# A change to a kernel

A Trainium2 kernel in raw Bass for eight cores. Each change is traced through the code before it is run; then its result is given, and at the end why.

## The inputs

From the reference program:

~~~python
D_MODEL = 1024
BATCH = 1
SEQ = 1024
DEPTH = 1
DEC_BATCH = 1
DEC_SEQ = 64
PAST_LEN = 1024
CHUNK = 64
HEAD_DIM = 64
N_HEADS = (D_MODEL // 2) // HEAD_DIM
ATT_DIM = N_HEADS * HEAD_DIM
CONV_DIM = D_MODEL // 2
CONV_W = 3
MIX_DIM = ATT_DIM + CONV_DIM
IN_DIM = 4 * ATT_DIM + N_HEADS + 4 * CONV_DIM
SPLIT_POINTS = (ATT_DIM, 2 * ATT_DIM, 3 * ATT_DIM, 4 * ATT_DIM, 4 * ATT_DIM + N_HEADS,
                4 * ATT_DIM + N_HEADS + CONV_DIM, 4 * ATT_DIM + N_HEADS + 2 * CONV_DIM,
                4 * ATT_DIM + N_HEADS + 3 * CONV_DIM)
Q_BLOCK = 128
ATTN_SCALE = HEAD_DIM ** -0.5
EPS = 1e-6
NEG = -1e30
kernel_name = "fox_shortconv_parallel_hybrid_step"
_drawn_inputs = setup_inputs
def setup_inputs(seed: int = 0) -> dict:
    key = jax.random.key(seed)
    ks = jax.random.split(key, 16)
    f32 = jnp.float32
    x_prompt = jax.random.normal(ks[0], (BATCH, SEQ, D_MODEL), f32)
    x_sample = jax.random.normal(ks[1], (DEC_BATCH, DEC_SEQ, D_MODEL), f32)
    cache_k = jax.random.normal(ks[2], (DEPTH, DEC_BATCH, PAST_LEN, N_HEADS, HEAD_DIM), f32)
    cache_v = jax.random.normal(ks[3], (DEPTH, DEC_BATCH, PAST_LEN, N_HEADS, HEAD_DIM), f32)
    cache_logf = jax.nn.log_sigmoid(3.0 + jax.random.normal(ks[4], (DEPTH, DEC_BATCH, PAST_LEN, N_HEADS), f32))
    state_conv = 0.5 * jax.random.normal(ks[5], (DEPTH, DEC_BATCH, CONV_W - 1, CONV_DIM), f32)
    norm_g = 1.0 + 0.01 * jax.random.normal(ks[6], (DEPTH, D_MODEL), f32)
    w_in = jax.random.normal(ks[7], (DEPTH, D_MODEL, IN_DIM), f32) * D_MODEL ** -0.5
    b_f = jax.random.uniform(ks[8], (DEPTH, N_HEADS), f32, minval=1.0, maxval=6.0)
    q_norm_g = 1.0 + 0.01 * jax.random.normal(ks[9], (DEPTH, HEAD_DIM), f32)
    k_norm_g = 1.0 + 0.01 * jax.random.normal(ks[10], (DEPTH, HEAD_DIM), f32)
    conv_w = jax.random.normal(ks[11], (DEPTH, CONV_W, CONV_DIM), f32) * CONV_W ** -0.5
    att_out_g = 1.0 + 0.01 * jax.random.normal(ks[12], (DEPTH, ATT_DIM), f32)
    conv_out_g = 1.0 + 0.01 * jax.random.normal(ks[13], (DEPTH, CONV_DIM), f32)
    w_out = jax.random.normal(ks[14], (DEPTH, MIX_DIM, D_MODEL), f32) * (0.5 * MIX_DIM ** -0.5)
    return {"x_prompt": x_prompt, "x_sample": x_sample, "cache_k": cache_k, "cache_v": cache_v,
            "cache_logf": cache_logf, "state_conv": state_conv, "norm_g": norm_g, "w_in": w_in,
            "b_f": b_f, "q_norm_g": q_norm_g, "k_norm_g": k_norm_g, "conv_w": conv_w,
            "att_out_g": att_out_g, "conv_out_g": conv_out_g, "w_out": w_out}
def setup_inputs(seed=0):
    import zlib
    import numpy as np
    out = dict(_drawn_inputs(seed))
    spreads = {}
    factors = {'cache_logf': 27.115,
     'state_conv': 9.285,
     'norm_g': 3.817,
     'q_norm_g': 8.0,
     'k_norm_g': 5.107,
     'att_out_g': 64.0,
     'conv_out_g': 64.0}
    for name, (base, spread) in spreads.items():
        noise = np.random.default_rng([zlib.crc32(name.encode()), seed]).standard_normal(out[name].shape)
        drawn = base * np.exp(spread * noise) if base else spread * noise
        out[name] = __import__('jax').numpy.asarray(drawn.astype(out[name].dtype))
    for name, factor in factors.items():
        out[name] = (out[name] * factor).astype(out[name].dtype)
    return out
~~~

## The kernel

This version passes the check below. Parts that the changes do not touch are left out, as marked.

~~~python
from contextlib import ExitStack
import concourse.bass as bass
from concourse import mybir
ALU = mybir.AluOpType
ACT = mybir.ActivationFunctionType
AX = mybir.AxisListType.X
F32 = mybir.dt.float32
F32R = mybir.dt.float32r
BF16 = mybir.dt.bfloat16
NCORES = 8
P = 128
DM = 1024
KD = DM // P
NH = 8
HD = 64
AD = NH * HD
CD = 512
CJ = CD // P
SEQ = 1024
NS = 64
QS = NS // NCORES
PAST = 1024
PB = SEQ // P
OWN = PB - 1
NT = PB + 1
NEW = PB
NB = 2 * PB + 1
EPS = 1e-6
HALO = 2
OC = HALO + P + HALO + QS
YC = OC - HALO
S0 = P + HALO
KVF = 2 * AD + NH
CHUNKS = [(0, 320), (320, 640), (640, KVF)]
K_A, K_B = 320, 192
V_B = 128
V_C = AD - V_B
NOWN = 24
KINDS = [("q", j) for j in range(CJ)] + [(k, j) for j in range(CJ) for k in "ChB"] + [("g", j) for j in range(CJ)] + [
    ("a", j) for j in range(CJ)]
NOUT = DM // P
OUT_ITEMS = [("z", 0), ("z", 1), ("z", 2), ("z", 3), ("a", 0), ("a", 1), ("a", 2), ("a", 3)]
SMALL = {}
# ... lines 44 to 46 left out
NSMALL = sum(n for _, n in SMALL.values())
TILES = [0, 1, PB] + list(range(2, PB))
XK = 2
W_FIRST = CHUNKS[0][1]
HALVES = [(slice(0, HD), slice(HD, P)), (slice(HD, P), slice(0, HD))]
WARM = 12
RAW = 3
SLOTS = RAW + 4
def build(nc, x_tiles, x_sample_t, x_rows, x_sample_rows, x_own, w_kvf, w_blocks, small, squares, masks, cached_kt, cached_v,
          cached_lf, y_t, k_own, v_own, lf_own, k_new, v_new, lf_new, last_u):
    ctx = ExitStack()
    with ctx:
        LIMIT = 229368
        def region(first, end=LIMIT):
            spot = [first]
            def put(name, shape, dt):
                size = 2 if dt == BF16 else 4
                for n in shape[1:]:
                    size *= n
                t = nc.alloc_sbuf_tensor_at(name, shape, dt, offset=spot[0])
                spot[0] += (size + 31) // 32 * 32
                assert spot[0] <= end, (name, spot[0], end)
                return t
            return put, spot
        put, spot = region(16512)
        squares_f = put("squares_f", [P, 2 * P], F32)
        ident, upto_f = squares_f[:, 0:P], squares_f[:, P:2 * P]
        ident_b = put("ident_b", [P, P], BF16)
        future_b = put("future_b", [P, P], BF16)
        mask_s_b = put("mask_s_b", [NS, NS], BF16)
        ones_f = put("ones_f", [P, P], F32)
        head_ones = put("head_ones", [P, P], F32)
        sel_s = put("sel_s", [2 * NH, NS], F32R)
        eps_c = put("eps_c", [P, 1], F32)
        warm = put("warm", [P, 1], F32)
        small_f = put("small_f", [P, NSMALL], F32)
        gx, gq, gk, gk_row, ga_g, gc_g, tap, past, b_bc, vis, bias = (small_f[:, c0:c0 + n] for c0, n in SMALL.values())
        tap = tap.rearrange("p (j n) -> p j n", j=CJ)
        past = past.rearrange("p (j n) -> p j n", j=CJ)
        gq_new = put("gq_new", [P, 1], F32)
        gq_prompt = put("gq_prompt", [P, 1], F32)
        u_last = put("u_last", [P, CJ, 4], F32)
# ... lines 89 to 109 left out
        q_f = scratch[:, 0:CJ * YC].rearrange("p (j n) -> p j n", j=CJ)
# ... lines 111 to 115 left out
        z_inv = put("z_inv", [P, YC], F32)
        conv_at = spot[0]
        z_sq = put("z_sq", [P, CJ, YC], F32)
        conv, _ = region(conv_at, spot[0])
        c_sb = conv("c_sb", [P, OC], F32)
        u_sb = conv("u_sb", [P, OC], F32)
        y_cv = conv("y_cv", [P, YC], F32)
        a_sq = region(conv_at, spot[0])[0]("a_sq", [P, CJ, YC], F32)
        qp_hi = put("qp_hi", [P, NH, P], F32R)
        qp_lo = put("qp_lo", [P, CJ, P], F32R)
        qs = put("qs", [P, CJ, NS], F32)
        kt = put("kt", [P, NH, SEQ], F32R)
        kt_new_at = spot[0]
        kt_new = put("kt_new", [P, CJ, NS], F32)
        masks_f = region(kt_new_at, spot[0])[0]("masks_f", [P, 2 * P], F32)
        v_at = spot[0]
        v_sb = put("v_sb", [P, NT, AD], F32)
        halves, _ = region(v_at + 5 * AD * 4, v_at + PB * AD * 4)
        s_part = halves("s_part", [NS, KVF - 2 * K_A], F32)
# ... lines 135 to 146 left out
        put, spot = region(first)
        w_hi = put("w_hi", [P, KD, KVF], F32R)
        w_lo = put("w_lo", [P, KD, KVF], F32R)
        xh = put("xh", [P, 2, KD * 2 * P], F32R)
        xr0 = put("xr0", [P, KD * P], F32)
        xt = put("xt", [P, DM], F32)
        k_out = k_sq
        put, spot = region(first)
        ckt = put("ckt", [P, CJ, PAST], F32)
        cv = put("cv", [P, PB, AD], F32)
        sel = put("sel", [2 * NH, NH, P], F32R)
        neg_ct = put("neg_ct", [2 * NH, NB * P], F32R)
        sums_at = spot[0]
        total = put("total", [P, NB, NH], F32)
        before = put("before", [P, NB, NH], F32)
        neg_c = put("neg_c", [P, NB, NH], F32)
        neg_c2 = put("neg_c2", [P, NB, NH, 2], F32)
        p_s = put("p_s", [NS, PAST + NS], F32)
        sums_end = spot[0]
        pt_s = put("pt_s", [P, NT, NS], F32)
        prob = put("prob", [P, 2, SEQ], F32)
# ... lines 168 to 173 left out
        put, _ = region(sums_at, sums_end)
        y_sum = put("y_sum", [P, 3, YC], F32)
        ps = ctx.enter_context(nc.psum_tensor("ps", [P, 8, 512], F32))
        sem = lambda name: ctx.enter_context(nc.semaphore(name))
# ... lines 178 to 194 left out
        consts_made = sem("consts_made")
        pads_made = sem("pads_made")
# ... lines 197 to 208 left out
        chunk_made = sem("chunk_made")
# ... lines 210 to 239 left out
        z_rooted = sem("z_rooted")
        gates_made = sem("gates_made")
        z_gated = sem("z_gated")
        f_step = sem("f_step")
        lf_made = sem("lf_made")
        sums_made = sem("sums_made")
        neg_c_made = sem("neg_c_made")
        sel_made = sem("sel_made")
        c_turned = sem("c_turned")
        c_taken_act = sem("c_taken_act")
        c_taken_dve = sem("c_taken_dve")
        scored = sem("scored")
        max_made = sem("max_made")
        exp_made = sem("exp_made")
        p_scaled = sem("p_scaled")
        p_turned = sem("p_turned")
        p_taken_dve = sem("p_taken_dve")
        p_taken_act = sem("p_taken_act")
        sample_den_made = sem("sample_den_made")
# ... lines 259 to 275 left out
        def rows(t):
            return P if t < PB else NS
        NEW_AT = TILES.index(PB)
        LAST = NT - 1
        def chunk_bank(p, c):
            return 3 + c if p == 1 else c
        CHUNK_ORDER = [(0, 1, 2)] * LAST + [(2, 0, 1)]
        def chunks_made(p, c):
            return 3 * p + CHUNK_ORDER[p].index(c) + 1
        def keys_turned(p):
            if p == NEW_AT:
                return kt_new_made, 1
            return kt_low_made, p + 1 if p < NEW_AT else p
        OWN_AT = {1: [0, 1], 2: [2], **{p: list(range(3 * p - 6, 3 * p - 3)) for p in range(3, LAST)}, LAST: list(range(18, NOWN))}
        def own_bank(b):
            return 6 + b if b < 2 else 3 + b % 2
        def slot(b):
            return (b + RAW) % SLOTS
        def block(b):
            i = slot(b)
            return w_raw[:, i, 0:KD * P] if i < RAW else ring[:, i - RAW, :]
        def out_block(branch, n):
            return NOWN + OUT_ITEMS.index((branch, n // 2))
        def block_ready(b):
            return block_loaded[slot(b)], 16 * ((b + RAW) // SLOTS + (slot(b) >= RAW))
        def block_used(b):
            if b < NOWN:
                return block_made, b + 1
            branch, m = OUT_ITEMS[b - NOWN]
            return (out_z_made if branch == "z" else out_a_made), 2 * m + 2
        def own_cols(kind):
            return slice(0, OC) if kind in "Ch" else slice(HALO, OC)
        def score_bank(i):
            return 0 if i % 2 else 3
        Z_BANKS = [2, 2, 2, 2, 3, 4, 2, 0]
        A_BANKS = [3, 4, 2, 0, 1, 5, 3, 4]
        def x_view(p):
            n = rows(TILES[p])
            return xh[:, p % 2, 0:KD * 2 * n].rearrange("p (k s n) -> p k s n", s=2, n=n)
        def x_raw(p):
            n = rows(TILES[p])
            return (xr1 if p == 1 else xr0)[:, 0:KD * n].rearrange("p (k n) -> p k n", n=n)
        C_GROUPS = [(8, 12, 2, False), (12, 16, 0, True), (16, 17, 1, False), (0, 4, 3, False), (4, 8, 4, True)]
        S_BANK = 5
        def c_taken(g):
            dve = C_GROUPS[g][3]
            return (c_taken_dve if dve else c_taken_act), sum(C_GROUPS[n][3] == dve for n in range(g + 1))
        program = ctx.enter_context(nc.Block())
        @program.sync
        def _(sp):
            def load_x(p):
                t = TILES[p]
                if p >= 2:
                    sp.wait_ge(x_low_made, p if p > 2 else 1)
                sp.dma_start(x_raw(p), x_tiles[t] if t < PB else x_sample_t).then_inc(x_loaded[p % 2], 16)
            def load_x_part(p, k0, k1, loaded):
                sp.dma_start(x_raw(p)[:, k0:k1, :], x_tiles[TILES[p]][:, k0:k1, :]).then_inc(loaded, 16)
            def load_xt(p):
                t = TILES[p]
                if p:
                    sp.wait_ge(x_squared, p)
                sp.dma_start(xt[0:rows(t), :], x_rows[t * P:(t + 1) * P, :] if t < PB else x_sample_rows).then_inc(xt_loaded, 16)
            def load_w(k):
                if k >= RAW:
                    sp.wait_ge(w_low_made, k - RAW + 1)
                sp.dma_start(w_raw[:, k % RAW, :], w_kvf[:, k, :]).then_inc(raw_loaded[k % RAW], 16)
            def load_block(b):
                i = slot(b)
                if b >= SLOTS:
                    sp.wait_ge(*block_used(b - SLOTS))
                elif i < RAW:
                    sp.wait_ge(w_low_made, KD)
                elif i == RAW + 1:
                    sp.wait_ge(x_low_made, 2)
                elif i > RAW + 1:
                    sp.wait_ge(own_normed, 1)
                sp.dma_start(block(b), w_blocks[b]).then_inc(block_loaded[i], 16)
# ... lines 353 to 363 left out
            sp.dma_start(squares_f[:, :], squares).then_inc(consts_loaded, 16)
            sp.dma_start(masks_f[:, :], masks).then_inc(consts_loaded, 16)
            load_w(5)
            load_xt(0)
# ... lines 368 to 373 left out
            load_xt(2)
            sp.dma_start(lf[:, NEW + 1:NB, :], cached_lf).then_inc(cache_lf_loaded, 16)
            load_block(2)
            for p in range(2, LAST):
# ... lines 378 to 387 left out
            for b in range(3 * LAST - 3, NOWN + 3):
                load_block(b)
            sp.wait_ge(chunk_made, 3 * NT)
            for half in (1, 0):
                cols = slice(half * 512, (half + 1) * 512)
# ... lines 393 to 418 left out
        def _(act):
            def x_high(p):
                act.wait_ge(x_loaded[p % 2], 16 * (p // 2 + 1))
                if p >= 2:
                    act.wait_ge(chunk_made, 3 * (p - 1))
                k0 = XK if p < 2 else 0
                act.copy(x_view(p)[:, k0:KD, 0, :], x_raw(p)[:, k0:KD, :]).then_inc(x_high_made, 1)
            def x_first(p):
                act.wait_ge(x_first_loaded[p], 16)
                act.copy(x_view(p)[:, 0:XK, 0, :], x_raw(p)[:, 0:XK, :]).then_inc(x_first_high, 1)
            def w_high(k, c0=0, c1=KVF):
                act.wait_ge(raw_loaded[k % RAW], 16 * (k // RAW + 1))
                act.activation(w_hi[:, k, c0:c1], w_raw[:, k % RAW, c0:c1], ACT.Copy, scale=gx[:, k:k + 1]).then_inc(
                    w_high_made if c1 == KVF else w_first_high, 1)
            def tok(p):
                t = TILES[p]
                r = rows(t)
                act.wait_ge(xt_loaded, 16 * (p + 1))
                act.activation(xt[0:r, :], xt[0:r, :], ACT.Square, accum_out=x_ss[0:r, t:t + 1]).then_inc(x_squared, 1)
                act.wait_ge(x_squared, p + 1)
                act.activation(x_rms[0:r, t:t + 1], x_ss[0:r, t:t + 1], ACT.Sqrt, scale=1.0 / DM, bias=eps_c[0:r, :]).then_inc(x_rooted, 1)
            def chunk_ready(p, c):
                if p == NEW_AT:
                    act.wait_ge(halves_added, c + 1)
                else:
                    act.wait_ge(chunk_made, chunks_made(p, c))
            def chunk_view(p, c):
                c0, c1 = CHUNKS[c]
                return s_whole[:, c0:c1] if p == NEW_AT else ps[:, chunk_bank(p, c), 0:c1 - c0]
            def square_a(p):
                r = rows(TILES[p])
                chunk_ready(p, 0)
                if p:
                    act.wait_ge(k_summed, p)
                act.activation(k_sq[0:r, 0:K_A], chunk_view(p, 0), ACT.Square)
            def square_b(p):
                t = TILES[p]
                r = rows(t)
                bank = chunk_view(p, 1)
                chunk_ready(p, 1)
                act.activation(k_sq[0:r, K_A:AD], bank[:, 0:K_B], ACT.Square).then_inc(k_squared, 1)
                act.wait_ge(x_inverted, p + 1)
                act.activation(v_sb[0:r, t, 0:V_B], bank[:, K_B:K_B + V_B], ACT.Copy, scale=x_inv[0:r, t:t + 1])
            def k_root(p):
                t = TILES[p]
                r = rows(t)
                act.wait_ge(k_summed, p + 1)
                act.wait_ge(x_inverted, p + 1)
                act.activation(k_rms[0:r, t, :], k_ss[0:r, t, :], ACT.Sqrt, scale=1.0 / HD, bias=k_eps[0:r, t:t + 1]).then_inc(k_rooted, 1)
            def take_vf(p):
                t = TILES[p]
                r = rows(t)
                bank = chunk_view(p, 2)
                chunk_ready(p, 2)
                act.wait_ge(x_inverted, p + 1)
                if t == NEW:
                    act.wait_ge(pads_made, 4)
                act.activation(v_sb[0:r, t, V_B:AD], bank[:, 0:V_C], ACT.Copy, scale=x_inv[0:r, t:t + 1])
                act.activation(fx[0:r, t, :], bank[:, V_C:V_C + NH], ACT.Copy, scale=x_inv[0:r, t:t + 1]).then_inc(vf_taken, 1)
            def take_halves(c):
                act.wait_ge(chunk_made, chunks_made(NEW_AT, c))
                c0, c1 = CHUNKS[c]
                if c:
                    act.wait_ge(halves_added, c)
                act.copy(s_part[:, 0:c1 - c0], ps[NS:P, chunk_bank(NEW_AT, c), 0:c1 - c0]).then_inc(halves_taken, 1)
            def kt_high(p):
                t = TILES[p]
                act.wait_ge(k_turned, p + 1)
                bank = ps[:, 5, :].rearrange("p (j n) -> p j n", j=CJ)
                if t < PB:
                    for odd, (r, _) in enumerate(HALVES):
                        ins = act.copy(kt[r, odd:NH:2, t * P:(t + 1) * P], bank[r])
                    ins.then_inc(kt_high_made, 1)
                else:
                    act.wait_ge(consts_made, 2)
                    act.copy(kt_new[:, :, :], bank[:, :, 0:NS]).then_inc(kt_new_made, 1)
            act.wait_ge(consts_made, 1)
            act.activation(warm[:, :], eps_c[:, :], ACT.Sqrt)
            act.wait_ge(small_loaded, 16)
# ... lines 498 to 537 left out
            for p in range(NEW_AT + 1, LAST):
# ... lines 539 to 553 left out
                if p == 3:
                    act.wait_ge(block_taken, CJ)
                    act.activation(q_sq, q_f, ACT.Square).then_inc(q_squared, 1)
                if p == 5:
                    act.wait_ge(q_scaled, 1)
                    for odd, (r, other) in enumerate(HALVES):
                        for to in (r, other):
                            ins = act.copy(qp_hi[to, odd:NH:2, :], q_f[r, :, 0:P])
                    ins.then_inc(q_high_made, 1)
                if p == LAST - 1:
                    act.wait_ge(block_taken, KINDS.index(("B", CJ - 1)) + 1)
# ... lines 565 to 577 left out
            kt_high(LAST)
            act.wait_ge(block_taken, NOWN)
            act.activation(ga[:, :, :], ga[:, :, :], ACT.Silu).then_inc(gates_made, 1)
            act.activation(gc[:, :, :], gc[:, :, :], ACT.Silu).then_inc(gates_made, 1)
            act.activation(warm[:, :], eps_c[:, :], ACT.Exp)
            def take_c(g):
                s0, s1, bank, dve = C_GROUPS[g]
                if not dve:
                    act.wait_ge(c_turned, g + 1)
                    act.copy(neg_ct[:, s0 * P:s1 * P], ps[0:2 * NH, bank, 0:(s1 - s0) * P]).then_inc(c_taken_act, 1)
            def soft_sample():
                act.wait_ge(max_made, 1)
                act.activation(p_s[:, :], ps[0:NS, S_BANK:S_BANK + 3, :].rearrange("p b n -> p (b n)")[:, 0:PAST + NS], ACT.Exp,
                               bias=neg_max[0:NS, NH:NH + 1], accum_out=den[0:NS, NH:NH + 1]).then_inc(exp_made, 1)
            def soft(i):
                act.wait_ge(max_made, i + 2)
                if i >= 2:
                    act.wait_ge(p_turned, 2 * i)
                s = score_bank(i)
                act.activation(prob[:, i % 2, :], ps[:, s:s + 2, :].rearrange("p b n -> p (b n)"), ACT.Exp,
                               bias=neg_max[:, i:i + 1], accum_out=den[:, i:i + 1]).then_inc(exp_made, 1)
            def p_second(i):
                act.wait_ge(p_turned, 2 * i + 4)
                if i >= 4:
                    act.wait_ge(weighed, i // 2 - 1)
                act.copy(pt[:, i // 2 % 2, CJ:PB, i % 2, :], ps[:, 6, :].rearrange("p (b n) -> p b n", n=P)).then_inc(p_taken_act, 1)
            def att_high(j):
                act.wait_ge(att_put, j + 1)
                act.activation(a_sq[:, j, :], att_t[:, j, :], ACT.Square).then_inc(a_squared, 1)
# ... lines 607 to 610 left out
            act.wait_ge(p_turned, 2)
            act.copy(pt_s[0:NS, NEW, :], ps[0:NS, 7, 0:NS]).then_inc(p_taken_act, 1)
            soft(1)
            p_second(0)
# ... lines 615 to 629 left out
            act.wait_ge(a_summed, 1)
            act.activation(a_inv[:, :], ps[:, 6, 0:YC], ACT.Sqrt, scale=1.0 / AD, bias=eps_c[:, :]).then_inc(a_rooted, 1)
        @program.gpsimd
        def _(pool):
            pool.memset(ones_f[:, :], 1.0).then_inc(pads_made, 1)
            pool.memset(qs[:, :, :], 0.0).then_inc(pads_made, 1)
            pool.memset(lf[:, NEW, :], 0.0).then_inc(pads_made, 1)
            pool.memset(fx[:, NEW, :], 0.0).then_inc(pads_made, 1)
            pool.memset(head_ones[:, :], 0.0).then_inc(pads_made, 1)
            pool.wait_ge(pads_made, 5)
            pool.memset(head_ones[0:HD, 0:HD], 1.0).then_inc(pads_made, 1)
            pool.memset(head_ones[HD:P, HD:P], 1.0).then_inc(pads_made, 1)
            pool.wait_ge(pads_made, 7)
            pool.wait_ge(own_squared, 1)
            for n, half in enumerate((CJ, 2, 1)):
                if n:
                    pool.wait_ge(own_folded, n)
                pool.tensor_tensor(own_sq[:, 0:half, :], own_sq[:, 0:half, :], own_sq[:, half:2 * half, :], ALU.add).then_inc(own_folded, 1)
            def fold(squares, folded, ready):
                for j in range(1, CJ):
                    pool.wait_ge(ready, j + 1)
                    if j > 1:
                        pool.wait_ge(folded, j - 1)
                    pool.tensor_tensor(squares[:, 0, :], squares[:, 0, :], squares[:, j, :], ALU.add).then_inc(folded, 1)
            fold(z_sq, z_folded, z_squared)
            fold(a_sq, a_folded, a_squared)
            for n in range(NOUT - 1):
                pool.wait_ge(out_z_put, n + 1)
                pool.wait_ge(y_normed, n + 1)
                pool.tensor_tensor(y_out[:, n, :], y_out[:, n, :], y_sum[:, n % 3, :], ALU.add).then_inc(y_made, 1)
        @program.vector
        def _(dve):
            done = [0]
            def link(ins):
                done[0] += 1
                ins.then_inc(dve_chain, 1)
                dve.wait_ge(dve_chain, done[0])
            def x_low(p):
                dve.wait_ge(x_high_made, p + 1)
                v = x_view(p)
                ks = slice(XK if p < 2 else 0, KD)
                dve.tensor_tensor(v[:, ks, 1, :], x_raw(p)[:, ks, :], v[:, ks, 0, :].bitcast(F32), ALU.subtract).then_inc(x_low_made, 1)
            def x_first(p):
                dve.wait_ge(x_first_high, p + 1)
                v = x_view(p)
                dve.tensor_tensor(v[:, 0:XK, 1, :], x_raw(p)[:, 0:XK, :], v[:, 0:XK, 0, :].bitcast(F32), ALU.subtract).then_inc(x_first_low, 1)
            def w_lower(k, c0=0, c1=KVF):
                high, low, n = (w_high_made, w_low_made, k + 1) if c1 == KVF else (w_first_high, w_first_low, 1)
                dve.wait_ge(high, n)
                dve.scalar_tensor_tensor(out=w_lo[:, k, c0:c1], in0=w_raw[:, k % RAW, c0:c1], scalar=gx[:, k:k + 1],
                                         in1=w_hi[:, k, c0:c1].bitcast(F32), op0=ALU.mult, op1=ALU.subtract).then_inc(low, 1)
            def tok(p):
                t = TILES[p]
                r = rows(t)
                dve.wait_ge(x_rooted, p + 1)
                dve.tensor_scalar(k_eps[0:r, t:t + 1], x_ss[0:r, t:t + 1], EPS / DM, EPS * EPS, ALU.mult, ALU.add)
                dve.reciprocal(x_inv[0:r, t:t + 1], x_rms[0:r, t:t + 1]).then_inc(x_inverted, 1)
            def k_sum(p):
                t = TILES[p]
                r = rows(t)
                dve.wait_ge(k_squared, p + 1)
                dve.tensor_reduce(k_ss[0:r, t, :], k_sq[0:r, :].rearrange("p (h d) -> p h d", h=NH), AX, ALU.add).then_inc(k_summed, 1)
            def k_norm(p):
                t = TILES[p]
                r = rows(t)
                heads = lambda a: a.rearrange("p (h d) -> p h d", d=HD)
                dve.wait_ge(k_rooted, p + 1)
                link(dve.reciprocal(k_inv[0:r, t, :], k_rms[0:r, t, :]))
                if p >= 2:
                    dve.wait_ge(k_turned, p - 1)
                na = K_A // HD
                for c, (h0, h1) in enumerate(((0, na), (na, NH))):
                    src = s_whole[:, h0 * HD:h1 * HD] if t == NEW else ps[:, chunk_bank(p, c), 0:(h1 - h0) * HD]
                    dve.tensor_tensor(heads(kn[0:r, p % 2, h0 * HD:h1 * HD]), heads(src),
                                      k_inv[0:r, t, h0:h1].unsqueeze(2).to_broadcast([r, h1 - h0, HD]), ALU.mult).then_inc(k_taken, 1)
                if t >= OWN:
                    dve.wait_ge(k_taken, 2 * p + 2)
                    out = k_out[:, :] if t == OWN else s_whole[:, 0:AD]
                    dve.tensor_tensor(heads(out), heads(kn[0:r, p % 2, :]),
                                      gk_row[0:r, :].unsqueeze(1).to_broadcast([r, NH, HD]), ALU.mult).then_inc(k_gained, 1)
            def add_halves(c):
                c0, c1 = CHUNKS[c]
                dve.wait_ge(halves_taken, c + 1)
                dve.tensor_tensor(s_whole[:, c0:c1], ps[0:NS, chunk_bank(NEW_AT, c), 0:c1 - c0], s_part[:, 0:c1 - c0],
                                  ALU.add).then_inc(halves_added, 1)
            def kt_low(p):
                t = TILES[p]
                if t < PB:
                    dve.wait_ge(kt_high_made, keys_turned(p)[1])
                    bank = ps[:, 5, :].rearrange("p (j n) -> p j n", j=CJ)
                    cols = slice(t * P, (t + 1) * P)
                    for odd, (r, other) in enumerate(HALVES):
                        ins = dve.tensor_tensor(kt[other, odd:NH:2, cols], bank[r], kt[r, odd:NH:2, cols].bitcast(F32), ALU.subtract)
                    ins.then_inc(kt_low_made, 1)
            def take_block(b):
                kind, j = KINDS[b]
                cols = own_cols(kind)
                got = ps[:, own_bank(b), 0:cols.stop - cols.start]
                dve.wait_ge(block_made, b + 1)
                if kind in "qag":
                    to = {"q": q_f, "a": ga, "g": gc}[kind]
                    dve.tensor_copy(to[:, j, :], got).then_inc(block_taken, 1)
                if kind == "C":
                    dve.tensor_copy(c_sb[:, :], got).then_inc(block_taken, 1)
                    dve.wait_ge(block_taken, b + 1)
                if kind == "h":
                    dve.tensor_tensor(u_sb[:, :], got, c_sb[:, :], ALU.mult).then_inc(block_taken, 1)
                    dve.wait_ge(block_taken, b + 1)
                    s = slice(HALO + P, HALO + P + HALO)
                    link(dve.tensor_tensor(u_sb[:, s], u_sb[:, s], past[:, j, :], ALU.add))
                    dve.tensor_copy(u_last[:, j, 0:2], u_sb[:, P:P + HALO]).then_inc(u_kept, 1)
                    dve.tensor_copy(u_last[:, j, 2:4], u_sb[:, OC - HALO:OC]).then_inc(u_kept, 1)
                    link(dve.tensor_scalar(y_cv[:, :], u_sb[:, 0:YC], tap[:, j, 0:1], None, ALU.mult))
                    for n in (1, 2):
                        link(dve.scalar_tensor_tensor(out=y_cv[:, :], in0=u_sb[:, n:n + YC], scalar=tap[:, j, n:n + 1],
                                                      in1=y_cv[:, :], op0=ALU.mult, op1=ALU.add))
                if kind == "B":
                    dve.tensor_tensor(z[:, j, :], got, y_cv[:, :], ALU.mult).then_inc(block_taken, 1)
                    dve.wait_ge(block_taken, b + 1)
            def own_norm(k0, k1):
                for k in range(k0, k1):
                    ins = dve.scalar_tensor_tensor(out=ho[:, k, :], in0=xo[:, k, :], scalar=gx[:, k:k + 1], in1=r_own[:, :],
                                                   op0=ALU.mult, op1=ALU.mult)
                if k1 == KD:
                    ins.then_inc(own_normed, 1)
            def q_norm():
                dve.wait_ge(pads_made, 4)
                dve.wait_ge(q_rooted, 2)
                link(dve.reciprocal(q_sq, q_sq))
                link(dve.tensor_tensor(q_f, q_f, q_sq, ALU.mult))
                for j in range(CJ):
                    for half in range(2):
                        r = slice(half * HD, (half + 1) * HD)
                        h = 2 * j + half
                        ins = dve.tensor_scalar(qs[r, j, h * QS:(h + 1) * QS], q_f[r, j, S0:YC], gq_new[r, :], None, ALU.mult)
                ins.then_inc(q_ready, 1)
                dve.tensor_scalar(q_f[:, :, 0:P], q_f[:, :, 0:P], gq_prompt[:, :], None, ALU.mult).then_inc(q_scaled, 1)
            dve.memset(eps_c[:, :], EPS).then_inc(consts_made, 1)
            dve.wait_ge(small_loaded, 16)
            w_lower(0, 0, W_FIRST)
# ... lines 770 to 784 left out
            w_lower(6)
            own_norm(3, KD)
            w_lower(7)
            tok(0)
            tok(1)
            dve.wait_ge(consts_loaded, 32)
            dve.tensor_copy(ident_b[:, :], ident)
            dve.tensor_copy(future_b[:, :], masks_f[:, 0:P])
            dve.tensor_copy(mask_s_b[:, :], masks_f[0:NS, P:P + NS])
            dve.tensor_copy(sel_s[:, :], masks_f[0:2 * NH, P + NS:2 * P]).then_inc(consts_made, 1)
            k_sum(0)
            x_low(2)
            k_norm(0)
            k_sum(1)
            k_norm(1)
            take_block(0)
            take_block(1)
            kt_low(0)
            tok(2)
# ... lines 804 to 812 left out
            for p in range(NEW_AT + 1, LAST):
# ... lines 814 to 817 left out
                k_sum(p)
                take_block(b + 1)
                k_norm(p)
                tok(p + 1)
                if p == 4:
                    q_norm()
                take_block(b + 2)
                if p == 6:
                    dve.wait_ge(q_high_made, 1)
                    for odd, (r, _) in enumerate(HALVES):
                        ins = dve.tensor_tensor(qp_lo[r, :, :], q_f[r, :, 0:P], qp_hi[r, odd:NH:2, :].bitcast(F32), ALU.subtract)
                    ins.then_inc(q_ready, 1)
            dve.wait_ge(vf_taken, NT)
            link(dve.tensor_tensor(fx[:, :, :], fx[:, :, :], b_bc[:, :].unsqueeze(1).to_broadcast([P, NT, NH]), ALU.add))
            link(dve.tensor_scalar(f2[:, :, :], fx[:, :, :], -1.0, None, ALU.mult))
            dve.tensor_tensor(f1[:, :, :], fx[:, :, :], f2[:, :, :], ALU.min).then_inc(f_step, 1)
            take_block(18)
            kt_low(LAST - 1)
            take_block(19)
            k_sum(LAST)
# ... lines 838 to 846 left out
            link(dve.tensor_tensor(f3[:, :, :], f3[:, :, :], f4[:, :, :], ALU.add))
            dve.wait_ge(pads_made, 4)
            dve.scalar_tensor_tensor(out=lf[:, 0:PB, :], in0=fx[:, 0:PB, :], scalar=0.0, in1=f3[:, 0:PB, :], op0=ALU.min, op1=ALU.subtract)
            dve.scalar_tensor_tensor(out=lf[0:NS, NEW, :], in0=fx[0:NS, NEW, :], scalar=0.0, in1=f3[0:NS, NEW, :], op0=ALU.min,
                                     op1=ALU.subtract).then_inc(lf_made, 1)
            kt_low(LAST)
            take_block(22)
# ... lines 854 to 859 left out
            for b in range(1, PB):
                link(dve.tensor_tensor(before[:, b:b + NEW + 2:NEW + 1, :], before[:, b - 1:b + NEW + 1:NEW + 1, :],
                                       total[:, b - 1:b + NEW + 1:NEW + 1, :], ALU.add))
            link(dve.tensor_tensor(before[:, NEW, :], before[:, NB - 1, :], total[:, NB - 1, :], ALU.add))
            link(dve.tensor_tensor(before[:, :, :], before[:, :, :], bias[:, :].unsqueeze(2).to_broadcast([P, NB, NH]), ALU.subtract))
            link(dve.scalar_tensor_tensor(out=neg_c[:, :, :], in0=ps[:, 7, 0:n].rearrange("p (b h) -> p b h", h=NH), scalar=-1.0,
                                          in1=before[:, :, :], op0=ALU.mult, op1=ALU.subtract))
            link(dve.tensor_copy(neg_c2[:, :, :, 0].bitcast(F32R), neg_c[:, :, :]))
            dve.tensor_tensor(neg_c2[:, :, :, 1], neg_c[:, :, :], neg_c2[:, :, :, 0], ALU.subtract).then_inc(neg_c_made, 1)
            dve.tensor_copy(sel[:, :, :], sel_s[:, 0:NS:QS].bitcast(F32).unsqueeze(2).to_broadcast([2 * NH, NH, P])).then_inc(sel_made, 1)
            def take_c(g):
                s0, s1, bank, by_dve = C_GROUPS[g]
                if by_dve:
                    dve.wait_ge(c_turned, g + 1)
                    dve.tensor_copy(neg_ct[:, s0 * P:s1 * P], ps[0:2 * NH, bank, 0:(s1 - s0) * P]).then_inc(c_taken_dve, 1)
            def top_sample():
                dve.wait_ge(scored, 1)
                dve.tensor_reduce(neg_max[0:NS, NH:NH + 1], ps[0:NS, S_BANK:S_BANK + 3, :].rearrange("p b n -> p (b n)")[:, 0:PAST + NS], AX,
                                  ALU.max, negate=True).then_inc(max_made, 1)
            def top(i):
                dve.wait_ge(scored, i + 2)
                s = score_bank(i)
                dve.tensor_reduce(neg_max[:, i:i + 1], ps[:, s:s + 2, :].rearrange("p b n -> p (b n)"), AX,
                                  ALU.max, negate=True).then_inc(max_made, 1)
            def scale_p(i):
                dve.wait_ge(exp_made, i + 2)
                link(dve.reciprocal(rden[:, i:i + 1], den[:, i:i + 1]))
                dve.tensor_scalar(prob[:, i % 2, :], prob[:, i % 2, :], rden[:, i:i + 1], None, ALU.mult).then_inc(p_scaled, 1)
            def p_first(i):
                dve.wait_ge(p_turned, 2 * i + 3)
                if i >= 4:
                    dve.wait_ge(weighed, i // 2 - 1)
                dve.tensor_copy(pt[:, i // 2 % 2, 0:CJ, i % 2, :], ps[:, 5, :].rearrange("p (b n) -> p b n", n=P)).then_inc(p_taken_dve, 1)
            def put_att(j):
                dve.wait_ge(weighed, j + 1)
                c0 = j % 2 * 2 * P
                dve.tensor_copy(att_t[0:HD, j, 0:P], ps[0:HD, 7, c0:c0 + P])
                dve.tensor_copy(att_t[HD:P, j, 0:P], ps[HD:P, 7, c0 + P:c0 + 2 * P]).then_inc(att_put, 1)
                dve.wait_ge(att_put, j + 1)
                dve.tensor_tensor(att_g[:, j, :], att_t[:, j, :], ga[:, j, :], ALU.mult).then_inc(att_gated, 1)
            def put_z(n):
                dve.wait_ge(out_z_made, n + 1)
                dve.tensor_tensor(y_out[:, n, :], ps[:, Z_BANKS[n], 0:YC], y_out[:, n, :], ALU.add).then_inc(out_z_put, 1)
# ... lines 903 to 919 left out
            link(ins)
            dve.tensor_tensor(z[:, :, :], z[:, :, :], z_inv[:, :].unsqueeze(1).to_broadcast([P, CJ, YC]), ALU.mult).then_inc(z_gated, 1)
            for i in range(2, NH):
                scale_p(i - 1)
# ... lines 924 to 928 left out
                if i == 3:
                    dve.wait_ge(o_turned, 1)
                    for half in range(2):
# ... lines 932 to 934 left out
                        ins = dve.tensor_copy(att_t[r, :, S0:YC], src[:, :, 0:QS])
                    ins.then_inc(sample_put, 1)
                if i in (4, 6):
                    put_att(i // 2 - 2)
# ... lines 939 to 952 left out
            def finish(n):
                dve.wait_ge(out_a_made, n + 1)
                if n < NOUT - 1:
                    if n >= 3:
                        dve.wait_ge(y_made, n - 2)
                    dve.tensor_tensor(y_sum[:, n % 3, :], ps[:, A_BANKS[n], 0:YC], a_inv[:, :], ALU.mult).then_inc(y_normed, 1)
                else:
                    dve.wait_ge(y_made, n - 2)
                    link(dve.tensor_tensor(y_sum[:, n % 3, :], ps[:, A_BANKS[n], 0:YC], a_inv[:, :], ALU.mult))
                    dve.tensor_tensor(y_out[:, n, :], y_out[:, n, :], y_sum[:, n % 3, :], ALU.add).then_inc(y_last_made, 1)
# ... lines 963 to 965 left out
        def _(pe):
            def product(out, a_hi, a_lo, b_hi_, b_lo_, first, last):
                pe.matmul(out, a_hi, b_hi_, start=first, stop=False)
                pe.matmul(out, a_hi, b_lo_, start=False, stop=False)
                return pe.matmul(out, a_lo, b_hi_, start=False, stop=last)
# ... lines 971 to 983 left out
            def chunk_whole(p, c):
                before_p = 0 if p == 2 else p - 1
                if before_p == NEW_AT:
                    pe.wait_ge(halves_added, c + 1)
                elif c < 2:
                    pe.wait_ge(k_taken, 2 * before_p + c + 1)
                else:
                    pe.wait_ge(vf_taken, before_p + 1)
                for k in range(KD):
                    m = chunk(p, c, k)
                m.then_inc(chunk_made, 1)
            def turn_k(p):
                r = rows(TILES[p])
# ... lines 997 to 1010 left out
            def own_block(b):
                w = block(b).rearrange("p (k n) -> p k n", k=KD)
                cols = own_cols(KINDS[b][0])
                out = ps[:, own_bank(b), 0:cols.stop - cols.start]
                pe.wait_ge(*block_ready(b))
                for k in range(KD):
                    m = pe.matmul(out, w[:, k, :], ho[:, k, cols], start=k == 0, stop=k == KD - 1)
                m.then_inc(block_made, 1)
            def own(b):
                if b == 0:
                    pe.wait_ge(own_normed, 1)
                elif b in (2, 3):
                    pe.wait_ge(k_taken, 4)
                elif b >= 4:
                    pe.wait_ge(block_taken, b - 1)
                own_block(b)
            pe.wait_ge(pads_made, 1)
            for n in range(WARM):
                pe.matmul(ps[:, 7, 0:P], ones_f[:, :], ones_f[:, :], start=True, stop=True)
            for k in range(KD):
# ... lines 1031 to 1034 left out
                for p in range(2):
# ... lines 1036 to 1039 left out
                    for c in range(3):
# ... lines 1041 to 1043 left out
                        if k == KD - 1:
                            m.then_inc(chunk_made, 1)
                if k == 3:
                    pe.wait_ge(own_folded, 3)
# ... lines 1048 to 1055 left out
            turn_k(1)
            chunk_whole(NEW_AT, 2)
            for p in range(NEW_AT + 1, LAST):
                b = OWN_AT[p][0]
                pe.wait_ge(x_low_made, p + 1)
                chunk_whole(p, 0)
                own(b)
                if p == 4:
                    pe.wait_ge(q_squared, 1)
                    pe.wait_ge(pads_made, 7)
                    for n in range(2):
                        pe.matmul(ps[:, 6 + n, 0:2 * YC], head_ones[:, :], q_sq[:, 2 * n:2 * n + 2, :].rearrange("p j n -> p (j n)"),
                                  start=True, stop=True).then_inc(q_summed, 1)
                turn_k(p - 1)
                chunk_whole(p, 1)
                own(b + 1)
                chunk_whole(p, 2)
                own(b + 2)
            pe.wait_ge(x_low_made, NT)
            chunk_whole(LAST, 2)
            own(18)
# ... lines 1077 to 1101 left out
            for s0, s1, bank, _ in C_GROUPS:
                if bank < 2:
                    pe.wait_ge(k_taken, 2 * NT)
                elif bank == 2:
                    pe.wait_ge(vf_taken, NT)
                else:
                    pe.wait_ge(block_taken, NOWN)
# ... lines 1109 to 1112 left out
            def score_sample():
                for g in (0, 1, 2):
                    pe.wait_ge(*c_taken(g))
                for half in range(2):
                    c0 = (NEW + 1) * P + half * 512
                    pe.matmul(ps[0:NS, S_BANK + half, :], sel_s[:, :], neg_ct[:, c0:c0 + 512], start=False, stop=True)
                out = ps[0:NS, S_BANK + 2, 0:NS]
                for j in range(CJ):
                    pe.matmul(out, qs[:, j, :], kt_new[:, j, :], start=j == 0, stop=False)
                pe.matmul(out, sel_s[:, :], neg_ct[:, NEW * P:NEW * P + NS], start=False, stop=False)
                pe.matmul(out, ident_b[0:NS, 0:NS], mask_s_b[:, :], start=False, stop=True).then_inc(scored, 1)
            def score(i):
                if i == 0:
                    pe.wait_ge(sel_made, 1)
                    pe.wait_ge(q_ready, 2)
                    pe.wait_ge(kt_low_made, PB)
                    pe.wait_ge(*c_taken(3))
                    pe.wait_ge(*c_taken(4))
                elif i >= 2:
                    pe.wait_ge(exp_made, i)
                r, j = HALVES[i % 2][0], i // 2
                for half in range(2):
                    out = ps[:, score_bank(i) + half, :]
                    cols = slice(half * 512, (half + 1) * 512)
                    pe.matmul(out, qp_hi[:, i, :], kt[:, i, cols], start=True, stop=False)
                    pe.matmul(out, qp_lo[r, j, :], kt[r, i, cols], start=False, stop=False)
                    m = pe.matmul(out, sel[:, i, :], neg_ct[:, cols], start=False, stop=half == 0)
                m = pe.matmul(out[:, 512 - P:512], ident_b[:, :], future_b[:, :], start=False, stop=True)
                m.then_inc(scored, 1)
            def turn_p(i):
                pe.wait_ge(p_scaled, i + 1)
                for g in range(2):
                    if i:
                        pe.wait_ge(*((p_taken_act, i + 1) if g else (p_taken_dve, i)))
                    for n in range(CJ):
                        b = CJ * g + n
                        m = pe.transpose(ps[:, 5 + g, n * P:(n + 1) * P], prob[:, i % 2, b * P:(b + 1) * P], ident)
                    m.then_inc(p_turned, 1)
            def turn_sample():
                pe.wait_ge(exp_made, 1)
                for b in range(PB):
                    m = pe.transpose(ps[:, 2, b * NS:(b + 1) * NS], p_s[:, b * P:(b + 1) * P], ident[0:NS, 0:NS])
                m.then_inc(p_turned, 1)
                pe.transpose(ps[0:NS, 7, 0:NS], p_s[:, PAST:PAST + NS], ident[0:NS, 0:NS]).then_inc(p_turned, 1)
            def weigh_sample(part):
                out = ps[0:NS, 2, :]
                if part == 0:
                    pe.wait_ge(sample_p_taken, 1)
                    pe.wait_ge(cache_v_loaded, 16)
                for b in range(CJ * part, CJ * part + CJ):
                    pe.matmul(out, pt_s[:, b, :], cv[:, b, :], start=b == 0, stop=False)
                if part:
                    pe.wait_ge(p_taken_act, 1)
                    pe.matmul(out, pt_s[0:NS, NEW, :], v_sb[0:NS, NEW, :], start=False, stop=True).then_inc(sample_weighed, 1)
            def weigh(p, part):
                if part == 0:
# ... lines 1169 to 1179 left out
            def project(branch, n, bank, k0, k1):
                b = out_block(branch, n)
                src = z if branch == "z" else att_g
                w = block(b).rearrange("p (i k n) -> p i k n", i=2, k=CJ)
                if k0 == 0:
                    pe.wait_ge(*block_ready(b))
                for k in range(k0, k1):
                    if branch == "a":
                        pe.wait_ge(att_gated, k + 1)
                    m = pe.matmul(ps[:, bank, 0:YC], w[:, n % 2, k, :], src[:, k, :], start=k == 0, stop=k == CJ - 1)
                if k1 == CJ:
                    m.then_inc(out_z_made if branch == "z" else out_a_made, 1)
# ... lines 1192 to 1203 left out
            def out_a_bank(n):
                bank = A_BANKS[n]
                if bank in A_BANKS[0:n]:
                    pe.wait_ge(y_normed, A_BANKS.index(bank) + 1)
                elif bank in Z_BANKS:
                    pe.wait_ge(out_z_put, max(m for m in range(NOUT) if Z_BANKS[m] == bank) + 1)
                elif bank == 5:
                    pe.wait_ge(p_taken_dve, NH)
                else:
                    pe.wait_ge(exp_made, NH + 1)
# ... lines 1214 to 1241 left out
            EARLY = 3
# ... lines 1243 to 1254 left out
_OUTS = [("y_t", (P, NOUT, YC)), ("k_own", (P, AD)), ("v_own", (P, AD)), ("lf_own", (P, NH)), ("k_new", (NS, AD)),
         ("v_new", (NS, AD)), ("lf_new", (NS, NH)), ("last_u", (P, CJ, 4))]
def kernel(**inputs):
# ... lines 1258 to 1264 left out
    def by_row_block(m):
        return np.ascontiguousarray(m.reshape(KD, P, -1).transpose(1, 0, 2))
    def by_channel(m):
        return np.ascontiguousarray(m.reshape(-1, CJ, P).transpose(2, 1, 0))
# ... lines 1269 to 1285 left out
    gains = {
        "gx": a["norm_g"][0].reshape(KD, P).T, "gq": np.tile(a["q_norm_g"][0], 2)[:, None], "gk": np.tile(a["k_norm_g"][0], 2)[:, None],
# ... lines 1288 to 1294 left out
    for c in range(NCORES):
# ... lines 1296 to 1305 left out
        seen = np.array([b <= c for b in order] + [True] * (NB - PB))
        rows = c * QS + np.tile(np.arange(QS), NH)
# ... lines 1308 to 1318 left out
    args = {n[3:]: nc.dram_tensor(n, v.shape, F32, kind="ExternalInput").ap() for n, v in maps[0].items()}
    for n, shape in _OUTS:
        args[n] = nc.dram_tensor(f"out_{n}", shape, F32, kind="ExternalOutput").ap()
# ... lines 1322 to 1332 left out
~~~

## The check

Each version is built for the chip and then run in the instruction-level simulator with its race detector on. The run must end, and the outputs must be finite and agree with the reference within bounds. A version can fail by a data race, a semaphore race, a deadlock, NaN or inf, wrong values, a read of memory that it has not written, or a refusal by the build. The simulator fills memory that was never written with NaN and refuses most reads of bytes that still belong to an earlier tile.

## Change 1, to the kernel above

~~~diff
--- before.py
+++ after.py
@@ -76,7 +76,7 @@
         mask_s_b = put("mask_s_b", [NS, NS], BF16)
         ones_f = put("ones_f", [P, P], F32)
         head_ones = put("head_ones", [P, P], F32)
-        sel_s = put("sel_s", [2 * NH, NS], F32R)
+        sel_s = put("sel_s", [P, NS], F32R)
         eps_c = put("eps_c", [P, 1], F32)
         warm = put("warm", [P, 1], F32)
         small_f = put("small_f", [P, NSMALL], F32)
@@ -122,7 +122,7 @@
         y_cv = conv("y_cv", [P, YC], F32)
         a_sq = region(conv_at, spot[0])[0]("a_sq", [P, CJ, YC], F32)
         qp_hi = put("qp_hi", [P, NH, P], F32R)
-        qp_lo = put("qp_lo", [P, CJ, P], F32R)
+        qp_lo = put("qp_lo", [P, NH, P], F32R)
         qs = put("qs", [P, CJ, NS], F32)
         kt = put("kt", [P, NH, SEQ], F32R)
         kt_new_at = spot[0]
@@ -154,8 +154,8 @@
         put, spot = region(first)
         ckt = put("ckt", [P, CJ, PAST], F32)
         cv = put("cv", [P, PB, AD], F32)
-        sel = put("sel", [2 * NH, NH, P], F32R)
-        neg_ct = put("neg_ct", [2 * NH, NB * P], F32R)
+        sel = put("sel", [P, NH, P], F32R)
+        neg_ct = put("neg_ct", [P, NB * P], F32R)
         sums_at = spot[0]
         total = put("total", [P, NB, NH], F32)
         before = put("before", [P, NB, NH], F32)
@@ -246,6 +246,7 @@
         neg_c_made = sem("neg_c_made")
         sel_made = sem("sel_made")
         c_turned = sem("c_turned")
+        c_cleared = sem("c_cleared")
         c_taken_act = sem("c_taken_act")
         c_taken_dve = sem("c_taken_dve")
         scored = sem("scored")
@@ -584,7 +585,8 @@
                 s0, s1, bank, dve = C_GROUPS[g]
                 if not dve:
                     act.wait_ge(c_turned, g + 1)
-                    act.copy(neg_ct[:, s0 * P:s1 * P], ps[0:2 * NH, bank, 0:(s1 - s0) * P]).then_inc(c_taken_act, 1)
+                    act.wait_ge(c_cleared, 1)
+                    act.copy(neg_ct[0:2 * NH, s0 * P:s1 * P], ps[0:2 * NH, bank, 0:(s1 - s0) * P]).then_inc(c_taken_act, 1)
             def soft_sample():
                 act.wait_ge(max_made, 1)
                 act.activation(p_s[:, :], ps[0:NS, S_BANK:S_BANK + 3, :].rearrange("p b n -> p (b n)")[:, 0:PAST + NS], ACT.Exp,
@@ -636,10 +638,11 @@
             pool.memset(lf[:, NEW, :], 0.0).then_inc(pads_made, 1)
             pool.memset(fx[:, NEW, :], 0.0).then_inc(pads_made, 1)
             pool.memset(head_ones[:, :], 0.0).then_inc(pads_made, 1)
-            pool.wait_ge(pads_made, 5)
+            pool.memset(qp_lo[:, :, :].bitcast(F32), 0.0).then_inc(pads_made, 1)
+            pool.wait_ge(pads_made, 6)
             pool.memset(head_ones[0:HD, 0:HD], 1.0).then_inc(pads_made, 1)
             pool.memset(head_ones[HD:P, HD:P], 1.0).then_inc(pads_made, 1)
-            pool.wait_ge(pads_made, 7)
+            pool.wait_ge(pads_made, 8)
             pool.wait_ge(own_squared, 1)
             for n, half in enumerate((CJ, 2, 1)):
                 if n:
@@ -652,6 +655,8 @@
                         pool.wait_ge(folded, j - 1)
                     pool.tensor_tensor(squares[:, 0, :], squares[:, 0, :], squares[:, j, :], ALU.add).then_inc(folded, 1)
             fold(z_sq, z_folded, z_squared)
+            pool.wait_ge(chunk_made, 3 * NT)
+            pool.memset(neg_ct[:, :].bitcast(F32), 0.0).then_inc(c_cleared, 1)
             fold(a_sq, a_folded, a_squared)
             for n in range(NOUT - 1):
                 pool.wait_ge(out_z_put, n + 1)
@@ -791,7 +796,7 @@
             dve.tensor_copy(ident_b[:, :], ident)
             dve.tensor_copy(future_b[:, :], masks_f[:, 0:P])
             dve.tensor_copy(mask_s_b[:, :], masks_f[0:NS, P:P + NS])
-            dve.tensor_copy(sel_s[:, :], masks_f[0:2 * NH, P + NS:2 * P]).then_inc(consts_made, 1)
+            dve.tensor_copy(sel_s[:, :], masks_f[:, P + NS:2 * P]).then_inc(consts_made, 1)
             k_sum(0)
             x_low(2)
             k_norm(0)
@@ -824,8 +829,9 @@
                 take_block(b + 2)
                 if p == 6:
                     dve.wait_ge(q_high_made, 1)
+                    dve.wait_ge(pads_made, 8)
                     for odd, (r, _) in enumerate(HALVES):
-                        ins = dve.tensor_tensor(qp_lo[r, :, :], q_f[r, :, 0:P], qp_hi[r, odd:NH:2, :].bitcast(F32), ALU.subtract)
+                        ins = dve.tensor_tensor(qp_lo[r, odd:NH:2, :], q_f[r, :, 0:P], qp_hi[r, odd:NH:2, :].bitcast(F32), ALU.subtract)
                     ins.then_inc(q_ready, 1)
             dve.wait_ge(vf_taken, NT)
             link(dve.tensor_tensor(fx[:, :, :], fx[:, :, :], b_bc[:, :].unsqueeze(1).to_broadcast([P, NT, NH]), ALU.add))
@@ -866,12 +872,13 @@
                                           in1=before[:, :, :], op0=ALU.mult, op1=ALU.subtract))
             link(dve.tensor_copy(neg_c2[:, :, :, 0].bitcast(F32R), neg_c[:, :, :]))
             dve.tensor_tensor(neg_c2[:, :, :, 1], neg_c[:, :, :], neg_c2[:, :, :, 0], ALU.subtract).then_inc(neg_c_made, 1)
-            dve.tensor_copy(sel[:, :, :], sel_s[:, 0:NS:QS].bitcast(F32).unsqueeze(2).to_broadcast([2 * NH, NH, P])).then_inc(sel_made, 1)
+            dve.tensor_copy(sel[:, :, :], sel_s[:, 0:NS:QS].bitcast(F32).unsqueeze(2).to_broadcast([P, NH, P])).then_inc(sel_made, 1)
             def take_c(g):
                 s0, s1, bank, by_dve = C_GROUPS[g]
                 if by_dve:
                     dve.wait_ge(c_turned, g + 1)
-                    dve.tensor_copy(neg_ct[:, s0 * P:s1 * P], ps[0:2 * NH, bank, 0:(s1 - s0) * P]).then_inc(c_taken_dve, 1)
+                    dve.wait_ge(c_cleared, 1)
+                    dve.tensor_copy(neg_ct[0:2 * NH, s0 * P:s1 * P], ps[0:2 * NH, bank, 0:(s1 - s0) * P]).then_inc(c_taken_dve, 1)
             def top_sample():
                 dve.wait_ge(scored, 1)
                 dve.tensor_reduce(neg_max[0:NS, NH:NH + 1], ps[0:NS, S_BANK:S_BANK + 3, :].rearrange("p b n -> p (b n)")[:, 0:PAST + NS], AX,
@@ -1062,7 +1069,7 @@
                 own(b)
                 if p == 4:
                     pe.wait_ge(q_squared, 1)
-                    pe.wait_ge(pads_made, 7)
+                    pe.wait_ge(pads_made, 8)
                     for n in range(2):
                         pe.matmul(ps[:, 6 + n, 0:2 * YC], head_ones[:, :], q_sq[:, 2 * n:2 * n + 2, :].rearrange("p j n -> p (j n)"),
                                   start=True, stop=True).then_inc(q_summed, 1)
@@ -1130,12 +1137,11 @@
                     pe.wait_ge(*c_taken(4))
                 elif i >= 2:
                     pe.wait_ge(exp_made, i)
-                r, j = HALVES[i % 2][0], i // 2
                 for half in range(2):
                     out = ps[:, score_bank(i) + half, :]
                     cols = slice(half * 512, (half + 1) * 512)
                     pe.matmul(out, qp_hi[:, i, :], kt[:, i, cols], start=True, stop=False)
-                    pe.matmul(out, qp_lo[r, j, :], kt[r, i, cols], start=False, stop=False)
+                    pe.matmul(out, qp_lo[:, i, :], kt[:, i, cols], start=False, stop=False)
                     m = pe.matmul(out, sel[:, i, :], neg_ct[:, cols], start=False, stop=half == 0)
                 m = pe.matmul(out[:, 512 - P:512], ident_b[:, :], future_b[:, :], start=False, stop=True)
                 m.then_inc(scored, 1)
~~~

### Trace

1. The hunks, in order.
- `sel_s` grows from 16 to 128 partitions; its free size stays at 64 fp32.
- `qp_lo` goes from `[P, CJ, P]` to `[P, NH, P]`.
- `sel` and `neg_ct` grow from 16 to 128 partitions.
- Semaphore `c_cleared` is new.
- ACT `take_c` gains a wait on it and writes rows `0:2 * NH`.
- Pool gains a memset of `qp_lo`, and its `pads_made` waits move from 5 and 7 to 6 and 8.
- Pool gains a memset of `neg_ct` between the two folds.
- DVE copies all 128 rows into `sel_s`.
- DVE waits `pads_made` 8 and writes `qp_lo[r, odd:NH:2, :]`.
- DVE makes `sel` on 128 rows, and its `take_c` gains the same wait.
- PE waits `pads_made` 8 before `head_ones`.
- `score` uses the full `qp_lo[:, i, :]` and `kt[:, i, cols]`; `r, j` is removed.

2. Space. `put` multiplies `shape[1:]` only, so `sel_s` (256 bytes), `sel` (4096) and `neg_ct` (17*128*4 = 8704) do not grow. `qp_lo` grows from 2048 to 4096 bytes per partition, and everything after it moves up by 2048. The overlays are placed from `spot[0]` or `v_at`, so they move with their hosts. The total needs declarations in left-out lines 89 to 146, so it cannot be formed. The many overlays suggest a full map, so this stays a real uncertainty.

3. `pads_made`. Pool increments once each for `ones_f`, `qs`, `lf`, `fx`, `head_ones` and `qp_lo`: 1 to 6. Then `wait_ge(pads_made, 6)`, two block memsets, 7 and 8. Could the value 4 that ACT and DVE wait for now mean something else? The new memset is sixth, and the Trainium skill's GPSIMD page gives an instruction's completion as a join of all eight cores, while its PSUM page calls the GpSimdE queue strict FIFO, so 4 still covers `qs`, `lf` and `fx`. The overwrite of the `head_ones` blocks waits for 6, which includes its zeroing. PE's 8 covers both blocks. No printed wait remains at 7.

4. `qp_lo` content. Head i = 2j + odd. For `odd = 0`, r is rows 0 to 63 and heads 0, 2, 4, 6 receive `q_f[r, j]` minus `qp_hi`; for `odd = 1`, r is rows 64 to 127 and heads 1, 3, 5, 7. Each operand is 64 by 4 by 128, all starting in the same quadrant. The other half of each head is zero from the memset. DVE's `wait_ge(pads_made, 8)` stands before the write, so the memset cannot land on top. PE waits `q_ready` 2, which the second tensor instruction increments; the first is ahead on the same queue, as it was. No written row is missed.

5. `score`. In `kt`, head 0 holds the high part in rows 0 to 63 (`kt_high`) and the low part in 64 to 127 (`kt_low` writes `other`). The old second matmul was qlo times khi on `r`. The new one adds zero times the low part on the other half. For i = 0, 3 and 7 the row halves are 0, 1, 1, matching `HALVES[i % 2][0]`. Is a NaN possible through zero times something? Both halves of `kt` are written before `kt_low_made` reaches PB, and PE waits that at i = 0. The sum is the old one.

6. `neg_ct` memory. From `first`: `ckt` 0 to 16384, `cv` to 32768, `sel` to 36864, `neg_ct` to 45568. `w_hi` is 8*1032*4 = 33024 bytes, and `w_lo` runs from 33024 to 66048. So the memset falls wholly inside `w_lo`, whose printed reader is PE (`chunk` itself is left out). Pool waits `chunk_made` 27, which `chunk_whole(LAST, ...)` gives at its last chunk, order (2, 0, 1). The tensor engine page states that MATMULs complete in program order, so 27 means every `w_lo` read is over. The writes of `w_lo` precede those reads.

7. Does the Pool position deadlock? The memset waits behind `fold(z_sq, z_folded, z_squared)`, which needs `z_squared` up to 4. ACT has `act.wait_ge(block_taken, KINDS.index(("B", CJ - 1)) + 1)` at p = 7, that is 4 + 12 = 16, before `take_c` is even defined; the squares themselves are in left-out lines. `fold` itself waits only `z_squared` and `z_folded`. `chunk_made` 27 depends on `k_taken`, `vf_taken` and `x_low_made`, all before the score stage. So `c_cleared` can rise while ACT and DVE stand in `take_c`, and neither of them is needed for it as far as printed lines show. `fold(a_sq, ...)` comes after and its producers come later still. No cycle is visible.

8. Readers of `neg_ct`. Each `take_c` waits `c_cleared` before writing rows 0 to 15. The five groups cover column blocks 8-12, 12-16, 16-17, 0-4, 4-8: all 17. PE waits groups 0, 1, 2 in `score_sample` and 3, 4 in `score`. Rows 16 to 127 come from the memset, and each `c_taken` increment follows a wait on it. The reads of all 128 rows are therefore ordered and written. `c_cleared` has a single increment, so its wait has one meaning.

9. `sel` and `sel_s`. `masks_f[:, P + NS:2 * P]` is columns 192 to 256, 64 wide, equal to NS; the whole of `masks_f` is loaded and DVE waits `consts_loaded` 32. What the host puts in rows 16 and up is left out, but `neg_ct` is zero there, so finite values give nothing. `kt_new`, sharing the bytes of `masks_f`, still waits `consts_made` 2, which the enlarged copy increments. `sel` covers the tail of `w_hi` and part of `w_lo`, on 128 rows now. DVE has passed `k_sum(LAST)`, which waits `k_squared`, which ACT gives after `chunks_made(8, 1)` = 24 + 2 + 1 = 27. Ordered.

10. Legality. Pool memsets write SBUF as fp32 through a bitcast of an F32R tensor; Pool does not touch PSUM. The matmuls have K = 128 on both operands with the same start partition, and out widths stay at 512. Whether the builder objects to an F32 write into bytes later read as F32R the Trainium skill does not say; zero needs no rounding. This leaves a doubt and no finding.

11. Weighing. No race, wrong value or cycle follows from the printed lines. The remaining risks are the 2048 bytes of growth against an unseen total, and the F32 view of an F32R operand at the build. The riskiest new access is Pool's `neg_ct` memset inside old `w_lo`; `pool.wait_ge(chunk_made, 3 * NT)` closes it on one side and `wait_ge(c_cleared, 1)` on the other. The forecast is a pass, with a refusal by the build as the main alternative.

Verdict before the run: it passes the check (chance of passing: 68 in 100).

### Result

The version passed the check. It also gave the right result on a Trainium2 chip.

## Why change 1 passed

A near version failed with a data race:

~~~text
RaceCondition: Serialization hazard (Pool instruction with Q7 core 0 writing SBUF partitions 64-79 then Pool instruction with Q7 core 4 writing SBUF partitions 64-79): the earlier instruction is Pool instruction #11 and engine Pool is only synchronized with Pool instructions through #9 when the current instruction issues; two Q7 cores both reading, or both writing, the same 16 SBUF partitions at the same time can corrupt data and hang the Pool engine (seen on trn2 hardware). Make the Pool engine wait for the earlier instruction's completion before it issues the current one.
Earlier instruction:
[cut]
~~~

From that version to this one:

~~~diff
--- before.py
+++ after.py
@@ -639,8 +639,8 @@
             pool.memset(fx[:, NEW, :], 0.0).then_inc(pads_made, 1)
             pool.memset(head_ones[:, :], 0.0).then_inc(pads_made, 1)
-            pool.wait_ge(pads_made, 5)
+            pool.memset(qp_lo[:, :, :].bitcast(F32), 0.0).then_inc(pads_made, 1)
+            pool.wait_ge(pads_made, 6)
             pool.memset(head_ones[0:HD, 0:HD], 1.0).then_inc(pads_made, 1)
             pool.memset(head_ones[HD:P, HD:P], 1.0).then_inc(pads_made, 1)
-            pool.memset(qp_lo[:, :, :].bitcast(F32), 0.0).then_inc(pads_made, 1)
             pool.wait_ge(pads_made, 8)
             pool.wait_ge(own_squared, 1)
@@ -1070,5 +1070,5 @@
                 if p == 4:
                     pe.wait_ge(q_squared, 1)
-                    pe.wait_ge(pads_made, 7)
+                    pe.wait_ge(pads_made, 8)
                     for n in range(2):
                         pe.matmul(ps[:, 6 + n, 0:2 * YC], head_ones[:, :], q_sq[:, 2 * n:2 * n + 2, :].rearrange("p j n -> p (j n)"),
~~~

The easiest place to break was Pool's start. The rule comes from the message: two Q7 cores writing the same 16 partitions must be separated by a wait on completion. Cores are counted from the operand's start partition. `head_ones[HD:P, HD:P]` starts at 64, so core 0 writes 64-79, while a full-height memset has core 4 there.

In the near version `qp_lo` was cleared directly after that block with no wait between them. The message's core 0 then core 4 on 64-79 fits that pair; it names no tensors, but `head_ones[HD:P, HD:P]` is the only Pool operand that starts at 64, and the `qp_lo` memset is the only Pool instruction between it and the wait for 8. Its "through #9", with #11 earlier, fits a last wait that covers the full `head_ones` memset.

Here the `qp_lo` memset comes straight after the full `head_ones` memset, both starting at 0, so each core keeps its own partitions. `pool.wait_ge(pads_made, 6)` finishes both before the block at 64 is issued, and `pool.wait_ge(pads_made, 8)` finishes that block before the `own_sq` adds. The later `neg_ct` memset also starts at 0, as do the `fold` adds around it.

Elsewhere, `pool.wait_ge(chunk_made, 3 * NT)` and the `c_cleared` waits order the `neg_ct` clearing, and DVE's `pads_made` 8 orders `qp_lo`. The chip result was right too.

The trace in hindsight. Step 3 came nearest: it counted `pads_made` correctly and saw the wait for 6, but only as protection for the zeroing of `head_ones`. It did not ask which Q7 cores write partitions 64-79, so the near version's risk was never tested. Steps 4 and 8 soundly closed the data flow; step 6 did so only on the assumption that the unprinted reads of `w_lo` are PE's.

Two steps contain false words. Step 6: "whose printed reader is PE"; no printed line reads `w_lo`, since `chunk` is left out. Step 10: "out widths stay at 512"; the third `sel_s` matmul in `score_sample` is `NS` = 64 wide.

The pass settles the open space total of step 2 and the F32 memset over F32R bytes of step 10. Steps 2, 6, 7 and 9 leaned on left-out lines: step 2's "placed from `spot[0]` or `v_at`", for one, passes over the two overlays placed by `region(first)`, where the definition of `first` is not printed.

To carry over. When a Pool memset is added beside Pool instructions whose operands start at another partition, map each operand's Q7 cores from its start partition and check for a completion wait wherever different cores write the same 16 partitions.
